# A change to a kernel

A Trainium2 kernel in raw Bass. Each change is traced through the code before it is run; then its result is given, and at the end why.

## The inputs

From the reference program:

~~~python
D_MODEL = 1024
BATCH = 1
SEQ = 512
DEPTH = 1
DEC_BATCH = 8
DEC_SEQ = 4
PAST_LEN = 256
PAGE_SIZE = 128
GDN_HEADS = 8
GDN_HEAD_DIM = 64
GDN_WIDTH = GDN_HEADS * GDN_HEAD_DIM
CONV_WIDTH = 4
CONV_DIM = 3 * GDN_WIDTH
GDN_CHUNK = 64
FOX_HEADS = 8
FOX_HEAD_DIM = 64
FOX_WIDTH = FOX_HEADS * FOX_HEAD_DIM
Q_BLOCK = 128
N_EXPERTS = 64
N_GROUPS = 8
TOPK_GROUPS = 4
TOP_K = 8
EXPERT_FF = 256
SHARED_FF = 256
ROUTED_SCALE = 2.5
DEEPNORM_ALPHA = (2.0 * DEPTH) ** 0.25
DEEPNORM_BETA = (8.0 * DEPTH) ** -0.25
LN_EPS = 1e-5
RMS_EPS = 1e-6
IN_SIZES = (CONV_DIM, GDN_WIDTH, GDN_HEADS, GDN_HEADS, FOX_WIDTH, FOX_WIDTH, FOX_WIDTH, FOX_HEADS, D_MODEL, D_MODEL)
N_IN = sum(IN_SIZES)
kernel_name = 'hybrid_gdn_fox_moe_deepnorm_adaln_step'
~~~

The reference program's inputs, by name, type and shape:

~~~text
x_prompt: float32 [1, 512, 1024]
x_sample: float32 [8, 4, 1024]
c_prompt: float32 [1, 1024]
c_sample: float32 [8, 1024]
cache_k: float32 [1, 20, 128, 8, 64]
cache_v: float32 [1, 20, 128, 8, 64]
cache_logf: float32 [1, 20, 128, 8]
state_ssm: float32 [1, 8, 8, 64, 64]
state_conv: float32 [1, 8, 3, 1536]
page_table: int32 [8, 2]
w_ada: float32 [1, 1024, 6144]
b_ada: float32 [1, 6144]
w_in: float32 [1, 1024, 5656]
conv_w: float32 [1, 4, 1536]
gdn_a_log: float32 [1, 8]
gdn_dt_bias: float32 [1, 8]
gdn_norm_g: float32 [1, 64]
fox_f_bias: float32 [1, 8]
w_branch_a: float32 [1, 512, 1024]
w_branch_b: float32 [1, 512, 1024]
w_out: float32 [1, 1024, 1024]
ln1_g: float32 [1, 1024]
ln1_b: float32 [1, 1024]
w_router: float32 [1, 1024, 64]
router_bias: float32 [1, 64]
w_gate: float32 [1, 64, 1024, 256]
w_up: float32 [1, 64, 1024, 256]
w_down: float32 [1, 64, 256, 1024]
ws_gate: float32 [1, 1024, 256]
ws_up: float32 [1, 1024, 256]
ws_down: float32 [1, 256, 1024]
ln2_g: float32 [1, 1024]
ln2_b: float32 [1, 1024]
~~~

## The kernel

This version passes the check below. Parts that the changes do not touch are left out, as marked.

~~~python
import numpy as np
import concourse.bass as bass
from concourse import mybir
F32 = mybir.dt.float32
I32 = mybir.dt.int32
U32 = mybir.dt.uint32
ALU = mybir.AluOpType
ACT = mybir.ActivationFunctionType
AX = mybir.AxisListType
P = 128
D = 1024
KD = D // P
SEQ = 512
DB, DS = 8, 4
NS_TOK = DB * DS
PT = SEQ // P
NT = PT + 1
TOK = SEQ + NS_TOK
HALF = TOK // 2
TOKS = [P] * PT + [NS_TOK]
H, HD = 8, 64
W = H * HD
CW = W // P
CONV, CT = 4, 3 * W // P
E, GRP, TOPG, TOPK = 64, 8, 4, 8
# ... lines 26 to 29 left out
SCALE = HD ** -0.5
# ... lines 31 to 38 left out
LC = 768
# ... lines 40 to 45 left out
UNITS, LOADS = [], []
def segments(size, *loads_rows):
    owner = [load for load, rows in loads_rows for _ in range(rows // size)]
    return [(slice(size * i, size * i + size), load) for i, load in enumerate(owner)]
# ... lines 50 to 74 left out
class Tick:
    live = []
    def __init__(self, nc, name):
        self.sem, self.n = nc.alloc_semaphore(name), 0
        Tick.live.append(self)
    def inc(self, ins, by=1):
        ins.then_inc(self.sem, by)
        self.n += by
        return self.n
# ... lines 84 to 87 left out
def build(nc, A, O):
    Tick.live.clear()
    sb = nc.alloc_sbuf_tensor("arena", [P, 53200], F32)
    bank = [nc.alloc_psum_tensor(f"bank{i}", [P, 512], F32) for i in range(8)]
# ... lines 92 to 107 left out
    def done(tick, ins):
        nc.vector.wait_ge(tick.sem, tick.inc(ins))
# ... lines 110 to 128 left out
    E8 = const(H, P, p=H)
    E8_all = at(c - H * P, H, P)
    E8_odd = E8_all[64:64 + H]
# ... lines 132 to 138 left out
    bias24, nega, normg = const(24), const(H), const(HD)
    sm, beta, gdec, logf = const(NT, 24), const(NT, H), const(NT, H), const(NT, H)
    nF = const(TOK, p=H)
    nF_all = at(c - TOK, TOK)
    nF_odd = nF_all[64:64 + H]
# ... lines 144 to 203 left out
    def modulate(dve, g):
        step = chained(dve, vch)
        for kk in range(4 * g, 4 * g + 4):
            run = hT[:, kk, 0:SEQ]
            step(nc.vector.tensor_scalar(run, run, modT[:, KD + kk, 0:1], modT[:, kk, 0:1], ALU.mult, ALU.add))
        seqs = hT[:, 4 * g:4 * g + 4, SEQ:TOK].rearrange("p k (b t) -> p k b t", b=DB)
        by = lambda k0: modT[:, k0 + 4 * g:k0 + 4 * g + 4, 1:DB + 1].unsqueeze(3).to_broadcast([P, 4, DB, DS])
        step(nc.vector.tensor_tensor(seqs, seqs, by(KD), ALU.mult))
        done(hT_done, nc.vector.tensor_tensor(seqs, seqs, by(0), ALU.add))
    def mod_product(pe, i, out):
        w = arrived(pe, i)
        for k in range(KD):
            q = slice(QUAD * (k % 4), QUAD * (k % 4) + QUAD)
            mm = nc.tensor.matmul(out[q, :], cT[:, k, :], w[:, k, :], start=k < 4, stop=k >= 4)
        return mm
    with nc.Block() as block:
        @block.gpsimd
        def _(pool):
# ... lines 222 to 245 left out
            step(pool.memset(nF_all, 0.0))
            step(pool.memset(E8_all, 0.0))
            for one_of in (E8, E8_odd):
# ... lines 249 to 260 left out
        def _(act):
# ... lines 262 to 267 left out
            for t in range(NT):
                n = TOKS[t]
                for half in range(2):
                    act.wait_ge(xT_mm.sem, 2 * t + half + 1)
                    src = bank[4 + (2 * t + half) % 4][:, 0:4 * n].rearrange("p (k n) -> p k n", k=4)
                    xT_sb.inc(nc.scalar.copy(hT[:, 4 * half:4 * half + 4, t * P:t * P + n], src))
# ... lines 274 to 277 left out
            small.inc(act.dma_start(normg, A["gdn_norm_g"].broadcast_to([P, HD])), 16)
# ... lines 279 to 281 left out
        def _(pe):
# ... lines 283 to 291 left out
            def modT_product(i):
                pe.wait_ge(mod_sb.sem, i + 1)
                for k in range(4):
                    cols = slice(512 * MOD_ORDER[i] + P * k, 512 * MOD_ORDER[i] + P * k + P)
# ... lines 296 to 366 left out
    QUARTERS = [(slice(QUAD * q, QUAD * q + QUAD), slice(P * q, P * q + P)) for q in range(4)]
    def sample_major(out, lhs, w):
        for k in range(KD):
            for rows, cols in QUARTERS:
                mm = nc.tensor.matmul(out[rows, 0:P], lhs[:, k, SEQ:TOK], w[:, k, cols], start=k == 0, stop=k == KD - 1)
# ... lines 372 to 377 left out
    def keep_warm(out, n):
        for _ in range(n):
            nc.tensor.matmul(out, ident, ident, start=True, stop=True)
    with nc.Block() as block:
        @block.tensor
        def _(pe):
# ... lines 384 to 404 left out
            def values(t):
                pe.wait_ge(fk_sb.sem, t // 2 + 1)
                fv_mm.inc(token_major(bank[t].ap(), t, hT, w, slice(0, W)) if t < PT else sample_major(bank[t], hT, w))
            def gates(t):
                pe.wait_ge(fk_sb.sem, CW)
                sm_mm.inc(token_major(bank[7][0:TOKS[t], 24 * t:24 * t + 24], t, hT, w24, slice(0, 24)))
# ... lines 411 to 440 left out
            keep_warm(bank[7][:, P:2 * P], 7)
# ... lines 442 to 447 left out
        def _(act):
# ... lines 449 to 453 left out
            def take_values(t):
                act.wait_ge(fv_mm.sem, t + 1)
                for rows, cols in QUARTERS if t == PT else [(slice(0, P), slice(0, W))]:
                    ins = nc.scalar.copy(v_tm[0:TOKS[t], t, cols], bank[t][rows, 0:cols.stop - cols.start])
# ... lines 458 to 470 left out
            step(nc.scalar.mul(nF[:, 0:SEQ], bank[5][0:H, :], -1.0))
            step(nc.scalar.mul(nF_odd[:, 0:SEQ], bank[5][0:H, :], -1.0))
            nF_sb.inc(nc.scalar.mul(nF[:, SEQ:TOK], bank[6][0:H, 0:NS_TOK], -1.0))
        @block.vector
        def _(dve):
# ... lines 476 to 485 left out
            step(nc.vector.tensor_tensor(sm[:, 0:PT, :], src, b24(P).to_broadcast([P, PT, 24]), ALU.add))
# ... lines 487 to 492 left out
            lf_done.inc(nc.vector.scalar_tensor_tensor(logf, sm[:, :, 16:24], 0.0, spt[:, 2, :, 16:24], ALU.min, ALU.subtract))
            step(nc.vector.scalar_tensor_tensor(gdec, sm[:, :, 8:16], 0.0, spt[:, 2, :, 8:16], ALU.max, ALU.add))
            step(nc.vector.scalar_tensor_tensor(gdec, gdec, -1.0, nega.unsqueeze(1).to_broadcast([P, NT, H]), ALU.mult, ALU.mult))
# ... lines 496 to 510 left out
    PRE = CONV - 1 + SEQ
# ... lines 512 to 514 left out
    post, post_s = [at(X0 + 10616, SEQ), at(X0 + 4096, SEQ)], at(7680, CT, NS_TOK)
# ... lines 516 to 559 left out
    def gate_z(pe, t, part, ring):
# ... lines 561 to 566 left out
        for k in range(2 * part, 2 * part + 2):
            for rows, cols in QUARTERS if t == PT else [(slice(0, P), slice(0, W))]:
# ... lines 569 to 584 left out
    def conv_in(act, m, half):
        run, seqs = windows(pre[m % 2])
        src = filled(act, ("in", m, half))
        if half == 0:
            if m >= 2:
                act.wait_ge(conv_sum.sem, m - 1)
            read(("in", m, 0), nc.scalar.copy(run[:, CONV - 1:CONV - 1 + HALF], src[:, 0:HALF]))
            return
        step = chained(act, ach)
        step(nc.scalar.copy(run[:, CONV - 1 + HALF:PRE], src[:, 0:SEQ - HALF]))
        step(nc.scalar.copy(seqs[:, :, 0:CONV - 1], histT[:, m, 0:NH].rearrange("p (b i) -> p b i", b=DB)))
        read(("in", m, 1), nc.scalar.copy(seqs[:, :, CONV - 1:], src[:, SEQ - HALF:HALF].rearrange("p (b t) -> p b t", b=DB)))
# ... lines 597 to 600 left out
    def conv_tanh(act, m):
# ... lines 602 to 604 left out
        ach.inc(nc.scalar.activation(conv_e[:, 0:SEQ], post[m % 2], ACT.Tanh))
        conv_th.inc(nc.scalar.activation(conv_e[:, SEQ:TOK], post_s[:, m, :], ACT.Tanh))
    def conv_gate(dve, m):
        step = chained(dve, vch)
        dve.wait_ge(conv_th.sem, m + 1)
        step(nc.vector.scalar_tensor_tensor(post[m % 2], conv_e[:, 0:SEQ], 1.0, post[m % 2], ALU.add, ALU.mult))
        done(conv_act, nc.vector.scalar_tensor_tensor(post_s[:, m, :], conv_e[:, SEQ:TOK], 1.0, post_s[:, m, :], ALU.add, ALU.mult))
    def conv_part(dve, m, i):
        step = chained(dve, vch)
# ... lines 614 to 616 left out
        if i == 0:
# ... lines 618 to 622 left out
            step(nc.vector.tensor_copy(cnew[:, m, 0:CONV - 1], run[:, SEQ:PRE]))
            step(nc.vector.tensor_copy(cnew[:, m, CONV - 1:].rearrange("p (b i) -> p b i", b=DB), seqs[:, :, DS:]))
            step(nc.vector.tensor_scalar(out, run[:, 0:SEQ], wi, None, ALU.mult))
            step(nc.vector.tensor_scalar(outs, seqs[:, :, 0:DS], wi, None, ALU.mult))
        else:
            step(nc.vector.scalar_tensor_tensor(out, run[:, i:i + SEQ], wi, out, ALU.mult, ALU.add))
# ... lines 629 to 641 left out
    with nc.Block() as block:
        @block.tensor
        def _(pe):
            def scores(j):
# ... lines 646 to 648 left out
                n, low, high = P * (t + 1), slice(0, HD), slice(HD, P)
# ... lines 650 to 652 left out
                nc.tensor.matmul(odd, E8_all[high, h + 1, :], nF_all[high, 0:n], start=True, stop=False)
                s_mm.inc(nc.tensor.matmul(even, E8_all[low, h, :], nF_all[low, 0:n], start=False, stop=True))
# ... lines 655 to 677 left out
            for j, (t, h) in enumerate(JOBS):
# ... lines 679 to 689 left out
                for s in range(t + 1):
                    mm = nc.tensor.matmul(bank[4][:, h * HD:(h + 1) * HD], probT[j % 2][:, s, :],
                                          v_tm[:, s, h * HD:(h + 1) * HD], start=s == 0, stop=s == t)
# ... lines 693 to 695 left out
            keep_warm(bank[0][:, 0:P], 4)
            out_transposes(PT - 1)
            keep_warm(bank[0][:, 0:P], 6)
# ... lines 699 to 720 left out
        def _(dve):
            step = chained(dve, vch)
            def normalise(t):
# ... lines 724 to 726 left out
                cols = slice(H * t, H * t + H)
                step(nc.vector.reciprocal(rinv[:, cols], rsum[:, cols]))
                src = bank[4].ap().rearrange("p (h d) -> p h d", h=H)
                o_norm.inc(nc.vector.tensor_tensor(o_rows.rearrange("p (h d) -> p h d", h=H), src,
                                                   rinv[:, cols].unsqueeze(2).to_broadcast([P, H, HD]), ALU.mult))
# ... lines 732 to 753 left out
        def _(act):
            def take_oT(t):
                src = filled(act, ("oT", t))
                read(("oT", t), nc.scalar.copy(oTb[:, :, t * P:(t + 1) * P], src.ap().rearrange("p (c n) -> p c n", c=CW)))
# ... lines 758 to 767 left out
            read("history", nc.scalar.copy(histT, src[:, 0:CT * (NH + CONV)].rearrange("p (m n) -> p m n", m=CT)))
# ... lines 769 to 771 left out
            for j, (t, h) in enumerate(JOBS):
# ... lines 773 to 778 left out
                pT_sb.inc(nc.scalar.copy(probT[j % 2][:, 0:t + 1, :].rearrange("p s n -> p (s n)"), bank[2 + j % 2][:, 0:n]))
# ... lines 780 to 789 left out
        def _(pool):
# ... lines 791 to 794 left out
            for cc in range(CW):
                for par in range(2):
                    r = slice(HD * par, HD * par + HD)
                    dst = QB[r].rearrange("p (b c t) h -> p b c t h", b=DB, c=CW)[:, :, cc, :, 2 * cc + par]
                    step(nc.gpsimd.tensor_copy(dst, fq[r, cc, SEQ:TOK].rearrange("p (b t) -> p b t", b=DB)))
# ... lines 800 to 816 left out
    with nc.Block() as block:
        @block.tensor
        def _(pe):
# ... lines 820 to 830 left out
            def score(b):
# ... lines 832 to 856 left out
                for cc in range(CW):
                    nc.tensor.matmul(new, q(cc), fk[:, cc, SEQ:TOK], start=cc == 0, stop=False)
                ss_mm.inc(nc.tensor.matmul(new, EH, nF[:, SEQ:TOK], start=False, stop=True))
# ... lines 860 to 902 left out
        def _(act):
            def take(b):
# ... lines 905 to 907 left out
                for i in range(2):
                    ins = nc.scalar.copy(kT[b % 2][:, 2 * i:2 * i + 2, :], bank[i].ap().rearrange("p (c n) -> p c n", c=2))
                    kT_sb.inc(ins) if i else ach.inc(ins)
            def take_z(t):
                n, src = TOKS[t], filled(act, ("z", t))
                for rows, cols in QUARTERS if t == PT else [(slice(0, P), slice(0, W))]:
# ... lines 914 to 931 left out
            st_sb.inc(nc.scalar.copy(oTb[:, :, SEQ:TOK], bank[4][:, 352:352 + CW * NS_TOK].rearrange("p (c n) -> p c n", c=CW)))
        @block.vector
        def _(dve):
# ... lines 935 to 947 left out
            def back(b):
# ... lines 949 to 956 left out
                so_sb.inc(nc.vector.tensor_tensor(om.rearrange("p (h d) -> p h d", h=H), bank[5][0:NS_TOK, :].rearrange(
                    "p (h d) -> p h d", h=H), MB.unsqueeze(2).to_broadcast([NS_TOK, H, HD]), ALU.mult))
# ... lines 959 to 982 left out
    GT = nF[:, 0:SEQ]
# ... lines 984 to 988 left out
    scr = nc.dram_tensor("sample_rows", (DB, H, DS, 3, HD), F32).ap()
    scr_ab = nc.dram_tensor("sample_gates", (DB, H, DS, 2), F32).ap()
    scr_o = nc.dram_tensor("sample_out", (DB, H, DS, HD), F32).ap()
# ... lines 992 to 1014 left out
    def later_piece(pe, p):
# ... lines 1016 to 1034 left out
        if kind == "raw":
            for k in range(KD):
                q = slice(QUAD * (k % 4), QUAD * (k % 4) + QUAD)
# ... lines 1038 to 1047 left out
    def later_pieces(pe, place, count):
        for p in PIECES[next_piece[0]:next_piece[0] + count]:
            later_piece(pe, p)
        next_piece[0] += count
        ends[place] = sum(q[0] != "gate" or q[4] == 1 for q in PIECES[0:next_piece[0]])
    def later_out(act, place):
        while fill_rd.n < ends[place]:
# ... lines 1055 to 1058 left out
            if p[0] == "raw":
                if p[1]:
                    act.wait_ge(fill_mm.sem, GROUP_OF[("rows", p[1] - 1)] + 1)
                fill_rd.inc(nc.scalar.copy(raw, src.ap()))
            elif p[0] == "rows":
# ... lines 1064 to 1066 left out
                fill_rd.inc(nc.scalar.copy(mrow, src[:, 0:P]))
# ... lines 1068 to 1070 left out
            else:
# ... lines 1072 to 1075 left out
                fill_rd.inc(nc.scalar.copy(stage[j % 2][:, half * HALF:(half + 1) * HALF], src[:, 0:HALF]))
# ... lines 1077 to 1079 left out
    with nc.Block() as block:
        @block.tensor
        def _(pe):
# ... lines 1083 to 1096 left out
            later_pieces(pe, "squares", 6)
            later_pieces(pe, "norms", 6)
        @block.vector
        def _(dve):
            step = chained(dve, vch)
            for t in range(NT):
                x = qkv_tm[:, t, 0:2 * W]
                step(nc.vector.tensor_tensor(tmp1, x, x, ALU.mult))
                step(nc.vector.tensor_reduce(ss[:, t, :], tmp1.rearrange("p (h d) -> p h d", d=HD), AX.X, ALU.add))
            done(sq_sum, nc.vector.tensor_scalar(ss, ss, RMS_EPS, None, ALU.add))
            dve.wait_ge(g_mm.sem, 1)
            step(nc.vector.tensor_copy(G, bank[0][:, 0:32].rearrange("p (t h) -> p t h", t=PT)))
            step(nc.vector.tensor_scalar(negG, G, -1.0, None, ALU.mult))
            step(nc.vector.tensor_copy(gs[:, 3], bank[2][:, 0:32].rearrange("p (t h) -> p t h", t=PT)))
            step(nc.vector.tensor_copy(GT, bank[1][0:H, :]))
            done(g_sb, nc.vector.tensor_tensor(kdf, bank[0][:, 32:64].rearrange("p (t h) -> p t h", t=PT), G, ALU.subtract))
            dve.wait_ge(sq_root.sem, 1)
            step(nc.vector.reciprocal(ss, ss))
            step(nc.vector.tensor_scalar(ss[:, :, 0:H], ss[:, :, 0:H], HD ** -0.5, None, ALU.mult))
            for t in reversed(range(NT)):
                x = qkv_tm[:, t, 0:2 * W].rearrange("p (h d) -> p h d", d=HD)
                step(nc.vector.tensor_tensor(x, x, ss[:, t, :].unsqueeze(2).to_broadcast([P, 2 * H, HD]), ALU.mult))
        @block.scalar
        def _(act):
            step = chained(act, ach)
            step(nc.scalar.copy(ab[:, :, 0], beta[0:NS_TOK, PT, :]))
            ab_done.inc(nc.scalar.activation(ab[:, :, 1], gdec[0:NS_TOK, PT, :], ACT.Exp))
            act.wait_ge(cn_mm.sem, 1)
            n = CONV - 1 + NH
            for i in range(3):
# ... lines 1127 to 1132 stand in the diff
            sq_root.inc(nc.scalar.activation(ss, ss, ACT.Sqrt))
            later_out(act, "norms")
        @block.sync
        def _(sp):
            load_later(sp, 1)
            sp.wait_ge(fill_mm.sem, slab_end[1])
            load_later(sp, 2)
            sp.wait_ge(ab_done.sem, 1)
            for b in range(DB):
                rows_out.inc(sp.dma_start(scr_ab[b].rearrange("h t c -> t h c"), ab[DS * b:DS * b + DS]), 16)
            sp.wait_ge(cn_sb.sem, 3)
            n = CONV - 1
            stored.inc(sp.dma_start(A["conv_prompt"][0, 0], cnew_rows[0:n, :]), 16)
            stored.inc(sp.dma_start(A["conv_sample"][0].rearrange("b i c -> (b i) c"), cnew_rows[n:n + NH, :]), 16)
            sp.wait_ge(stored.sem, stored.n)
    trT = at(X0 + 9472, 4, CW, P)
    gqT_of = [trT[:, 3], gqT_odd]
    rows_of = [at(T1 + 6912, 4, W), at(T1 + 9472, 4, W)]
    kd_of = [at(T2, W), at(T1 + 8960, W)]
    dec_of = [at(T2 + 512, H, P), at(T2 + 1536, H, P)]
    Lm_of = [at(T2 + 2560, H, P), at(X0 + 4096, H, P)]
    Tm, Um, LT = (at(T2 + 3584 + 1024 * i, H, P) for i in range(3))
    P1 = LT
    NB = P // 16
    i16, x16, p16 = (at(a, 8, 16) for a in (i16_at, x16_at, p16_at))
    n16_d = nc.dram_tensor("key_blocks", (NB, H, 16, 16), F32).ap()
    x16_d = nc.dram_tensor("key_block_inverses", (NB, H, 2, 8, 16), F32).ap()
    S = at(T2 + 6656, CW, HD)
    u = at(T2 + 6912, W)
    sS, stmp = at(T1, HD, 32), at(T1 + 2048, HD, 32)
    sx = at(X0 + 13696, DS, 3, HD)
    sab, snab = at(X0 + 13696 + 768, DS, 2), at(X0 + 13696 + 776, DS)
    sv, so, skv = at(X0 + 13696 + 784, DS, 32), at(X0 + 13696 + 912, DS, 32), at(X0 + 13696 + 1040, 32)
    in_load, s_zero = Tick(nc, "sample_state_loaded"), Tick(nc, "state_zeroed")
    r_done, tr_mm, tr_sb, kk_mm, dec_sub, dec_exp, lt_done = (Tick(nc, n) for n in (
        "scaled_rows", "gdn_T_in_psum", "gdn_T_copied", "kk_product", "decay_diffs", "decay_matrix", "LT_done"))
    lm_done, p1_mm, p1_sb, q_mm, u_sb, t_mm, t_sb = (Tick(nc, n) for n in (
        "level_blocks_copied", "LT_product", "LT_product_copied", "TLT_product", "inverse_updated", "inverse_T", "inverse_T_copied"))
    w_mm, w1_sb, w2_sb, un_mm, un_sb, od_mm, st_sb2, o_sb = (Tick(nc, n) for n in (
        "w_products", "w1_copied", "w2_copied", "state_read", "u_done", "o_product", "state_updated", "o_copied"))
    state_out, so_back = Tick(nc, "sample_state_stored"), Tick(nc, "sample_out_moved")
    i16_made, lm_zero, by_in = Tick(nc, "block_identity_made"), Tick(nc, "level_blocks_zeroed"), Tick(nc, "scales_in_psum")
    n16_out, n16_in, x16_done, x16_out, um_in = (Tick(nc, n) for n in (
# ... lines 1176 to 1181 stand in the diff
        @block.tensor
        def _(pe):
            col = lambda h: slice((h % 4) * P, (h % 4 + 1) * P)
            part_of = lambda h: slice(HD * (h % 2), HD * (h % 2) + HD)
            half_of = lambda h: slice(HD * (h // 2), HD * (h // 2) + HD)
            def keys_and_decays(t):
                rows4 = rows_of[t % 2]
                pe.wait_ge(r_done.sem, 3 * t + 2)
                srcs = [qkv_tm[:, t, W:2 * W], rows4[:, 0], qkv_tm[:, t, 0:W], rows4[:, 1]]
                for i, s in enumerate(srcs):
                    if t and i == 2:
                        pe.wait_ge(u_sb.sem, 4 * t)
                    for cc in range(CW):
                        mm = nc.tensor.transpose(bank[i][:, cc * P:(cc + 1) * P], s[:, cc * P:(cc + 1) * P], ident)
# ... lines 1196 to 1203 stand in the diff
                    r = part_of(h)
# ... lines 1205 to 1211 stand in the diff
                if t:
                    pe.wait_ge(o_sb.sem, t)
                for hb in range(2):
                    for h in range(4 * hb, 4 * hb + 4):
                        mm = nc.tensor.transpose(bank[hb][:, col(h)], Um[:, h, :], ident)
                    t_mm.inc(mm)
                for l in range(NL):
                    k = 2 * (NL * t + l)
                    pe.wait_ge(lm_done.sem, t + 1)
                    for hb in range(2):
                        pe.wait_ge(t_sb.sem, k + hb + 1)
                        for h in range(4 * hb, 4 * hb + 4):
                            mm = nc.tensor.matmul(bank[hb][:, col(h)], Lm_of[l][:, h, :], Tm[:, h, :], start=True, stop=True)
                        p1_mm.inc(mm)
                    for hb in range(2):
                        pe.wait_ge(p1_sb.sem, k + hb + 1)
                        for h in range(4 * hb, 4 * hb + 4):
                            mm = nc.tensor.matmul(bank[2 + hb][:, col(h)], P1[:, h, :], Um[:, h, :], start=True, stop=True)
                        q_mm.inc(mm)
                    if l == 0:
                        later_pieces(pe, (t, "level"), 1)
                        for hb in range(2):
                            pe.wait_ge(u_sb.sem, k + hb + 1)
                            for h in range(4 * hb, 4 * hb + 4):
                                mm = nc.tensor.transpose(bank[hb][:, col(h)], Um[:, h, :], ident)
                            t_mm.inc(mm)
            def weighted_rows(t):
                rows4 = rows_of[t % 2]
                pe.wait_ge(u_sb.sem, 2 * NL * (t + 1))
                if t < PT - 1:
                    pe.wait_ge(lt_done.sem, t + 2)
                for h in range(H):
                    nc.tensor.matmul(bank[4][:, HD * h:HD * h + HD], Um[:, h, :], rows4[:, 3, HD * h:HD * h + HD], start=True, stop=True)
                for h in range(H):
                    mm = nc.tensor.matmul(bank[5][part_of(h), (h // 2) * P:(h // 2 + 1) * P], rows4[:, 2, HD * h:HD * h + HD], Um[:, h, :],
                                          start=True, stop=True)
                w_mm.inc(mm)
                later_pieces(pe, (t, "w"), 1)
                pe.wait_ge(w1_sb.sem, t + 1)
                pe.wait_ge(w2_sb.sem, t + 1)
            def states(t, ch):
                nw2T, kd, dec, gqT = rows_of[t % 2][:, 1].rearrange("p (c n) -> p c n", c=CW), kd_of[t % 2], dec_of[t % 2], gqT_of[t % 2]
                n = 2 * t + ch
                pe.wait_ge(st_sb2.sem, n) if n else pe.wait_ge(s_zero.sem, 1)
                k = slice(64 * ch, 64 * ch + 64)
                for h in range(H):
                    r = part_of(h)
                    mm = nc.tensor.matmul(bank[3 * (h % 2)][k, half_of(h)], nw2T[r, h // 2, k], S[r, h // 2, :], start=True, stop=True)
                un_mm.inc(mm)
                later_pieces(pe, (t, "state", ch), 1)
                pe.wait_ge(un_sb.sem, 2 * n + 2)
                for h in range(H):
# ... lines 1264 to 1270 stand in the diff
            for t in range(PT):
                levels(t)
                if t + 1 < PT:
# ... lines 1274 to 1280 stand in the diff
        @block.vector
        def _(dve):
            step = chained(dve, vch)
            hd = lambda v: v.rearrange("p (h d) -> p h d", h=H)
            wide = lambda v: v.unsqueeze(2).to_broadcast([P, H, HD])
            def scaled_rows(t, i):
                q, k, v = (hd(qkv_tm[:, t, W * j:W * j + W]) for j in range(3))
                r4 = rows_of[t % 2]
                if i == 0 and t:
                    dve.wait_ge(by_in.sem, t)
                    if t >= 2:
                        dve.wait_ge(od_mm.sem, 2 * (t - 1))
                out, x, by, in_psum = ((r4[:, 0], k, beta, 2), (r4[:, 1], q, gam, 0), (r4[:, 3], v, beta, 2), (kd_of[t % 2], k, kdf, 1),
                                       (r4[:, 2], hd(r4[:, 0]), gam, 0))[i]
                ins = nc.vector.tensor_tensor(hd(out), x, wide(by[:, t, :] if t == 0 else by_psum[:, in_psum]), ALU.mult)
                step(ins) if i in (2, 3) else done(r_done, ins)
            def keys_and_decays(t):
                dec = dec_of[t % 2]
                dve.wait_ge(kk_mm.sem, t + 1)
                for i in range(2):
                    d4 = bank[i].ap().rearrange("p (h n) -> p h n", h=4)
                    done(dec_sub, nc.vector.tensor_tensor(d4, d4, decneg.unsqueeze(1).to_broadcast([P, 4, P]), ALU.add))
                dve.wait_ge(dec_exp.sem, t + 1)
                for i in range(4):
                    pair = bank[KK_BANK[i]].ap().rearrange("p (h w n) -> p h w n", h=2, w=2)
                    first = 4 * (i % 2) + i // 2
                    hs = slice(first, first + 3, 2)
                    step(nc.vector.tensor_tensor(LT[:, hs, :], pair[:, :, 0, :], dec[:, hs, :], ALU.mult))
# ... lines 1309 to 1321 stand in the diff
                    hs = slice(4 * hb, 4 * hb + 4)
                    dve.wait_ge(q_mm.sem, k + hb + 1)
                    done(u_sb, nc.vector.tensor_tensor(Um[:, hs, :], Um[:, hs, :], bank[2 + hb].ap().rearrange("p (h n) -> p h n", h=4), ALU.subtract))
            def states(t, ch):
                w1 = rows_of[t % 2][:, 0]
                n = 2 * t + ch
                k = slice(64 * ch, 64 * ch + 64)
                dve.wait_ge(un_mm.sem, n + 1)
                for par in range(2):
# ... lines 1331 to 1337 stand in the diff
            step(nc.vector.memset(Um, 0.0))
            for Lm in Lm_of:
                done(lm_zero, nc.vector.memset(Lm, 0.0))
            for i in range(2, 5):
                scaled_rows(0, i)
            keys_and_decays(0)
            dve.wait_ge(i16_made.sem, 2)
            step(nc.vector.tensor_copy(x16[:, :, 0:1], i16[:, :, 0:1]))
            block_inverses(0)
            for t in range(PT):
                q = hd(qkv_tm[:, t, 0:W])
                if t + 1 < PT:
                    scaled_rows(t + 1, 0)
                    scaled_rows(t + 1, 1)
                inverse_level(t, 0)
                if t + 1 < PT:
                    for i in range(2, 5):
                        scaled_rows(t + 1, i)
                inverse_level(t, 1)
                if t + 1 < PT:
# ... lines 1358 to 1366 stand in the diff
                    step(nc.vector.tensor_copy(q[:, par::2, :], hd(bank[1 + 3 * par][:, :])[:, 0:CW, :]))
                done(o_sb, nc.vector.tensor_tensor(qkv_tm[:, t, 0:W], qkv_tm[:, t, 0:W], bank[5].ap(), ALU.add))
                if t < PT - 1:
                    step(nc.vector.tensor_tensor(u, qkv_tm[:, t, 0:W], qkv_tm[:, t, 0:W], ALU.mult))
                    step(nc.vector.tensor_reduce(ro[:, t, :], hd(u), AX.X, ALU.add))
        @block.scalar
        def _(act):
            def keys_and_decays(t):
                dec = dec_of[t % 2]
                act.wait_ge(tr_mm.sem, t + 1)
                if t >= 2:
                    act.wait_ge(od_mm.sem, 2 * (t - 1))
                for i in range(4):
                    dst = gqT_of[t % 2] if i == 3 else trT[:, i]
                    tr_sb.inc(nc.scalar.copy(dst, bank[i].ap().rearrange("p (c n) -> p c n", c=CW)))
                later_out(act, (t, "transposes"))
                for h in range(H):
                    act.wait_ge(dec_sub.sem, 2 * t + h // 4 + 1)
                    ins = nc.scalar.activation(dec[:, h, :], bank[h // 4][:, (h % 4) * P:(h % 4 + 1) * P], ACT.Exp, bias=negG[:, t, h:h + 1])
                    dec_exp.inc(ins) if h == H - 1 else ach.inc(ins)
                if t:
# ... lines 1388 to 1394 stand in the diff
                for b in range(2):
                    rows, cols = slice(64 * b, 64 * b + 32), slice(64 * b + 32, 64 * b + 64)
                    ins = nc.scalar.copy(Lm_of[1][rows, :, cols], LT[rows, :, cols])
                    lm_done.inc(ins) if b else ach.inc(ins)
                if t == 0:
                    scales_to_psum(1)
                    later_out(act, (t, "decay"))
            def scales_to_psum(t):
                ach.inc(nc.scalar.copy(by_psum[:, 0:2], gs[:, 1:3, t, :]))
                by_in.inc(nc.scalar.copy(by_psum[:, 2], beta[:, t, :]))
            def take_T(t, l):
                k = 2 * (NL * t + l)
                for hb in range(2):
                    act.wait_ge(t_mm.sem, k + hb + 1)
                    t_sb.inc(nc.scalar.copy(Tm[:, 4 * hb:4 * hb + 4, :], bank[hb].ap().rearrange("p (h n) -> p h n", h=4)))
            def take_P1(t, l):
                k = 2 * (NL * t + l)
                for hb in range(2):
                    act.wait_ge(p1_mm.sem, k + hb + 1)
                    p1_sb.inc(nc.scalar.copy(P1[:, 4 * hb:4 * hb + 4, :], bank[hb].ap().rearrange("p (h n) -> p h n", h=4)))
            later_out(act, "state before")
            keys_and_decays(0)
            for t in range(PT):
                if 0 < t < PT - 1:
                    act.wait_ge(o_sb.sem, t)
                    scales_to_psum(t + 1)
                later_out(act, (t, "inverse back"))
                take_T(t, 0)
                take_P1(t, 0)
# ... lines 1424 to 1431 left out
                for place in ((t, "w"), (t, "state", 0), (t, "state between"), (t, "state", 1)):
# ... lines 1433 to 1436 left out
        def _(sp):
            for b in range(DB):
                for i in range(3):
                    rows_out.inc(sp.dma_start(scr[b, :, :, i].rearrange("h t d -> t h d"),
                                              qkv_tm[DS * b:DS * b + DS, PT, W * i:W * i + W].rearrange("p (h d) -> p h d", h=H)), 16)
            st = A["state_ssm"][0].rearrange("b h k v -> (b h) k v")
            sp.wait_ge(rows_out.sem, rows_out.n)
            for half in range(2):
                r = slice(64 * half, 64 * half + 64)
                in_load.inc(sp.dma_start(sS[r], st[:, :, 32 * half:32 * half + 32]), 16)
                in_load.inc(sp.dma_start(sx[r], scr.rearrange("b h t i d -> (b h) t i d")), 16)
                in_load.inc(sp.dma_start(sab[r], scr_ab.rearrange("b h t c -> (b h) t c")), 16)
            def send_later(j):
                before = max(i for i in range(j) if LATER[i][1] == LATER[j][1])
                sp.wait_ge(fill_mm.sem, slab_end[before])
                load_later(sp, j)
            def store_key_blocks(t):
                sp.wait_ge(lt_done.sem, t + 1)
                for a in range(NB):
                    b16 = slice(16 * a, 16 * a + 16)
                    n16_out.inc(sp.dma_start(n16_d[a].rearrange("h j i -> j h i"), LT[b16, :, b16]), 16)
            def load_key_blocks(t):
                sp.wait_ge(n16_out.sem, 16 * NB * (t + 1))
                for g in range(2):
                    n16_in.inc(sp.dma_start(n16[64 * g:64 * g + 64], n16_d.rearrange("a h j i -> (a h) j i")), 16)
            def move_block_inverses(t):
                sp.wait_ge(x16_done.sem, t + 1)
                for g in range(2):
                    x16_out.inc(sp.dma_start(x16_d[:, :, g].rearrange("a h r i -> (a h) r i"), x16[64 * g:64 * g + 64]), 16)
                sp.wait_ge(x16_out.sem, 32 * (t + 1))
                for a in range(NB):
                    b16 = slice(16 * a, 16 * a + 16)
# ... lines 1469 to 1476 stand in the diff
            store_key_blocks(1)
            load_key_blocks(1)
            send_later(7)
            move_block_inverses(1)
            send_later(8)
            store_key_blocks(2)
            load_key_blocks(2)
            send_later(9)
            move_block_inverses(2)
            send_later(10)
            store_key_blocks(3)
            load_key_blocks(3)
            send_later(11)
            move_block_inverses(3)
            sp.wait_ge(st_sb2.sem, 2 * PT)
            sv4 = A["ssm_prompt"][0, 0].rearrange("(c two) k v -> two k c v", two=2)
            for par in range(2):
                stored.inc(sp.dma_start(sv4[par], S[64 * par:64 * par + 64]), 16)
        @block.gpsimd
        def _(pool):
            step = chained(pool, gch)
            for g in range(2):
                half = i16[64 * g:64 * g + 64]
                step(pool.memset(half, 0.0))
                i16_made.inc(pool.affine_select(out=half, in_=half, compare_op=ALU.not_equal, fill=1.0, base=8 * g,
                                                pattern=[[1, 8], [-1, 16]], channel_multiplier=0))
            pool.wait_ge(i16_made.sem, 2)
            for t in range(NT):
                z = z_tm[:, t, :].rearrange("p (h d) -> p h d", h=H)
                step(nc.gpsimd.tensor_tensor(z, z, normg.unsqueeze(1).to_broadcast([P, H, HD]), ALU.mult))
            pool.wait_ge(in_load.sem, 96)
            for half in range(2):
                r = slice(64 * half, 64 * half + 64)
                step(nc.gpsimd.tensor_copy(sv[r], sx[r, :, 2, 32 * half:32 * half + 32]))
            step(nc.gpsimd.tensor_scalar(snab, sab[:, :, 1], -1.0, None, ALU.mult))
            over_v = lambda x: x.unsqueeze(2).to_broadcast([P, HD, 32])
            by_v = stmp.rearrange("p k v -> p v k")
            TT, TS = nc.gpsimd.tensor_tensor, nc.gpsimd.tensor_scalar
            def sum_keys(out):
                n = HD // 2
# ... lines 1517 to 1520 left out
            for t in range(DS):
# ... lines 1522 to 1527 left out
                step(TT(stmp, over_v(kt), skv.unsqueeze(1).to_broadcast([P, HD, 32]), ALU.mult))
# ... lines 1529 to 1534 left out
            for half in range(2):
                r = slice(64 * half, 64 * half + 64)
# ... lines 1537 to 1552 left out
    with nc.Block() as block:
        @block.vector
        def _(dve):
# ... lines 1556 to 1562 left out
            done(ro_sum, nc.vector.tensor_scalar(ro, ro, 1.0 / HD, RMS_EPS, ALU.mult, ALU.add))
            dve.wait_ge(ro_root.sem, 1)
            step(nc.vector.reciprocal(ro, ro))
            for t in range(NT):
# ... lines 1567 to 1569 left out
                step(nc.vector.tensor_tensor(hd(o), hd(qkv_tm[:, t, 0:W]), ro[:, t, :].unsqueeze(2).to_broadcast([P, H, HD]), ALU.mult))
                done(on_done, nc.vector.tensor_tensor(o, o, z_tm[:, t, :], ALU.mult))
        @block.tensor
        def _(pe):
# ... lines 1574 to 1585 left out
            keep_warm(bank[3][:, 0:P], 6)
        @block.scalar
        def _(act):
            act.wait_ge(ro_sum.sem, 1)
            ro_root.inc(nc.scalar.activation(ro, ro, ACT.Sqrt))
            for t in range(NT):
                n = TOKS[t]
                act.wait_ge(onT_mm.sem, t + 1)
                onT_sb.inc(nc.scalar.copy(oTa[:, :, t * P:t * P + n], bank[t % 2][:, 0:CW * n].rearrange("p (c n) -> p c n", c=CW)))
# ... lines 1595 to 1638 left out
    over_d = nc.dram_tensor("overflow_table", (OVER, 2), I32).ap()
# ... lines 1640 to 1642 left out
    def load_mod(eng, dst, i, tick):
        cols = slice(D * i, D * i + D)
# ... lines 1645 to 1653 left out
    with nc.Block() as block:
# ... lines 1655 to 1666 left out
        def _(pool):
# ... lines 1668 to 1675 left out
            step(pool.iota(tokval[:, PT, :], pattern=[[1, TOPK]], base=SEQ * TOPK, channel_multiplier=TOPK, **fl))
# ... lines 1677 to 1762 left out
        both = gate_up_slot(n)
# ... lines 1764 to 1773 left out
    def row_indices(step, slots_f, floor_f, to_rows, from_rows):
        step(nc.vector.tensor_scalar(floor_f, slots_f, 1.0 / TOPK, -0.4375, ALU.mult, ALU.add))
        step(nc.vector.tensor_scalar(floor_f, floor_f, 8388608.0, None, ALU.add))
        step(nc.vector.tensor_scalar(floor_f, floor_f, 8388608.0, None, ALU.subtract))
# ... lines 1778 to 1852 left out
    one = [(slice(0, P), 0)]
# ... lines 1854 to 1862 left out
    with nc.Block() as block:
        @block.sync
        def _(sp):
# ... lines 1866 to 1886 left out
            def late(i):
                e = sp.value_load(over_d[bass.ds(i, 1), 0:1], min_val=0, max_val=E - 1)
                row = sp.value_load(over_d[bass.ds(i, 1), 1:2], min_val=0, max_val=E * LC - P)
                sp.wait_ge(ov_turn.sem, i + 1)
                load_expert(sp, 0, e, ov_w, ov_w)
                sp.dma_start(ov_f, list_rows[bass.ds(row, P), :]).then_inc(ov_l.sem, 16)
            late_units(sp, "sp", late)
            sp.wait_ge(all_rows.sem, 1)
            for t in TAIL:
                n = TOKS[t]
                if t == PT:
                    src = y_d[SEQ * TOPK:TOK * TOPK, :].rearrange("(i q c) d -> q i (c d)", q=4, c=2)
# ... lines 1899 to 1910 left out
        def _(pe):
            def out_rows(t, *halves):
                for half in halves:
                    pe.wait_ge(wo_read.sem, 2 * (t - 1) + half + 1)
                    wo_mm.inc(token_major(bank[half].ap(), t, mT, wo[half], slice(0, 512)) if t < PT else sample_major(bank[half], mT, wo[half]))
# ... lines 1916 to 1925 left out
            def logits(t):
# ... lines 1927 to 1932 left out
                if t < PT:
                    mm = token_major(out[:, 0:E], t, hT, wr, slice(0, E))
                else:
                    for k in range(KD):
                        for q in range(4):
                            mm = nc.tensor.matmul(out[QUAD * q:QUAD * q + QUAD, 0:E], hT[:, k, SEQ:TOK], wr[:, k, :],
# ... lines 1939 to 1946 left out
            def up(t):
# ... lines 1948 to 1955 left out
                for k in range(KD):
                    for q in range(4) if t == PT else ():
                        mm = nc.tensor.matmul(out[QUAD * q:QUAD * q + QUAD, 0:P], hT[:, k, SEQ:TOK], ws[0][:, q // 2, k, P * (q % 2):P * (q % 2) + P],
# ... lines 1959 to 2141 left out
        def _(act):
# ... lines 2143 to 2153 left out
            def take_h2T(t):
                n = TOKS[t]
                for half in range(2):
                    act.wait_ge(h2T_mm.sem, 2 * t + half + 1)
                    src = bank[2 + half][:, 0:4 * n].rearrange("p (k n) -> p k n", k=4)
                    h2T_sb.inc(nc.scalar.copy(hT[:, 4 * half:4 * half + 4, t * P:t * P + n], src))
# ... lines 2160 to 2170 left out
            def shared_hiddenT(t):
# ... lines 2172 to 2176 left out
                sT_sb.inc(nc.scalar.copy(shT[:, :, 0:n], src[:, 0:2 * n].rearrange("p (k n) -> p k n", k=2)))
# ... lines 2178 to 2200 left out
            def xT_low(u):
# ... lines 2202 to 2204 left out
                nc.scalar.copy(XT[u % 2][:, 0:4, :], bank[0].ap().rearrange("p (k n) -> p k n", k=4)).then_inc(xt_a.sem, 1)
# ... lines 2206 to 2210 left out
            def y_low(u):
# ... lines 2212 to 2214 left out
                nc.scalar.copy(Yb[u % RY][:, 0:512], bank[5][:, :]).then_inc(y_a.sem, 1)
# ... lines 2216 to 2231 left out
            def late(i):
                act.wait_ge(ov_xt.sem, i + 1)
                nc.scalar.copy(XT[0][:, 0:4, :], bank[0].ap().rearrange("p (k n) -> p k n", k=4)).then_inc(ov_xa.sem, 1)
# ... lines 2235 to 2237 left out
                nc.scalar.copy(Yb[0][:, 0:512], bank[5][:, :]).then_inc(ov_ya.sem, 1)
            late_units(act, "act", late)
            def diagonals(i):
                if i >= 2:
                    act.wait_ge(sum_mm.sem, i - 1)
                if TAIL[i] == PT:
                    for c in range(2):
                        for q in range(4):
                            rows = slice(QUAD * q, QUAD * q + QUAD)
# ... lines 2247 to 2263 left out
        def _(pool):
# ... lines 2265 to 2276 left out
            def gather(u):
                if u >= RX:
                    pool.wait_ge(xt_mm.sem, 2 * (u - RX) + 2)
                col = UNITS[u][0]
                gather_rows(Xg[u % RX], from_rows[:, col:col + 1]).then_inc(g_ld[u % RX].sem, 16)
            def scatter(u):
                pool.wait_ge(y_a.sem, u + 1)
                pool.wait_ge(y_v.sem, u + 1)
                col = UNITS[u][0]
                scatter_rows(to_rows[:, col:col + 1], Yb[u % RY]).then_inc(y_out[u % RY].sem, 16)
# ... lines 2287 to 2313 left out
        def _(dve):
# ... lines 2315 to 2320 left out
            def layernorm(t):
# ... lines 2322 to 2326 left out
                for half in range(2):
                    dve.wait_ge(wo_mm.sem, 2 * t + half + 1)
                    for rows, part in QUARTERS if t == PT else [(slice(0, P), slice(0, 512))]:
                        cols = slice(512 * half + part.start, 512 * half + part.stop)
# ... lines 2331 to 2339 left out
                step(TS(r, r, stat[0:n, 12:13], stat[0:n, 13:14], ALU.subtract, ALU.mult))
# ... lines 2341 to 2351 left out
            def choose(t):
# ... lines 2353 to 2361 left out
                other, own = gsc[:, t, :].unsqueeze(1).to_broadcast([P, 8, 8]), gsc[:, t, :].unsqueeze(2).to_broadcast([P, 8, 8])
# ... lines 2363 to 2368 left out
                step(TS(rank8[:, t, :], rank8[:, t, :], 1e30, 1e30, ALU.mult, ALU.subtract))
                g8 = lambda v: v[:, t, :].rearrange("p (g e) -> p g e", g=8)
                step(TT(g8(msk), g8(sbias), rank8[:, t, :].unsqueeze(2).to_broadcast([P, 8, 8]), ALU.add))
# ... lines 2372 to 2374 left out
            def address(t):
# ... lines 2376 to 2383 left out
                else:
                    for q in range(4):
                        rows = slice(QUAD * q, QUAD * q + QUAD)
# ... lines 2387 to 2398 left out
            def shared_fold(t):
                n = TOKS[t]
                dve.wait_ge(sd_mm.sem, t + 1)
                for half in range(2):
                    cols = slice(512 * half, 512 * half + 512)
# ... lines 2404 to 2407 left out
            def totals():
                done(tot_done, TT(base, base, ebase, ALU.subtract))
            def rank_experts():
                ids, e = iotaE[0:E], iotap[0:E]
                step(STT(keyf, base[0:E], float(E), ids, ALU.mult, ALU.subtract))
                dve.wait_ge(cnt_mm.sem, 1)
                count = bank[7][0:E, E:E + 1]
                step(STT(keyp, count, float(E), e, ALU.mult, ALU.subtract))
# ... lines 2416 to 2420 left out
            def order_and_excess():
# ... lines 2422 to 2424 left out
                step(TT(excess, by_rank[:, 1:2], caps, ALU.subtract))
# ... lines 2426 to 2429 left out
            def overflow_rows():
# ... lines 2431 to 2434 left out
                step(TT(sums[:, 0:1], sums[:, 0:1], over, ALU.subtract))
                step(TS(m1s, ids, sums[:, 0:1], None, ALU.is_ge))
                step(TT(m1s, m1s, m2s, ALU.subtract))
# ... lines 2438 to 2460 left out
            def unit_indices():
                dve.wait_ge(lists_in.sem, 16)
                step(nc.vector.tensor_copy(quad, ranked[:, 0:QUAD].unsqueeze(1).to_broadcast([E, 4, QUAD])))
                done(dup_done, nc.vector.tensor_copy(twice, ranked[:, 0:64].unsqueeze(1).to_broadcast([E, 2, 64])))
                dve.wait_ge(unit_mm.sem, 1)
                got = bank[5]
                low, high, last = slice(0, 64), slice(64, P), slice(96, P)
# ... lines 2468 to 2508 left out
            def fold_beside(kind, t):
# ... lines 2510 to 2513 left out
                cols = slice(512 * half, 512 * half + 512)
# ... lines 2515 to 2556 left out
            def late(i):
# ... lines 2558 to 2562 left out
                nc.vector.tensor_scalar(ov_floor, ov_floor, 8388608.0, None, ALU.subtract).then_inc(ov_c3.sem, 1)
# ... lines 2564 to 2577 left out
            for i, t in enumerate(TAIL):
# ... lines 2579 to 2584 left out
                for half in range(2):
                    cols = slice(512 * half, 512 * half + 512)
# ... lines 2587 to 2602 left out
                step(STT(a, a, st[:, 12:13], lng2[0:n], ALU.subtract, ALU.mult))
# ... lines 2604 to 2608 left out
OUT = dict(y_prompt=(1, SEQ, D), y_sample=(DB, DS, D), k_prompt=(1, 1, SEQ, H, HD), v_prompt=(1, 1, SEQ, H, HD),
           logf_prompt=(1, 1, SEQ, H), ssm_prompt=(1, 1, H, HD, HD), conv_prompt=(1, 1, CONV - 1, 3 * W),
           k_sample=(1, DB, DS, H, HD), v_sample=(1, DB, DS, H, HD), logf_sample=(1, DB, DS, H),
           ssm_sample=(1, DB, H, HD, HD), conv_sample=(1, DB, CONV - 1, 3 * W))
# ... lines 2613 to 2626 left out
~~~

## The check

Each version is built for the chip and then run in the instruction-level simulator with its race detector on. The run must end, and the outputs must be finite and agree with the reference within bounds. A version can fail by a data race, a semaphore race, a deadlock, NaN or inf, wrong values, a read of memory that it has not written, or a refusal by the build. The simulator fills memory that was never written with NaN and refuses most reads of bytes that still belong to an earlier tile. The race detector takes semaphore waits and drains, with what follows from them, as order. Queue order serves between TensorE's matmuls and transposes, except in the row-tile case below; on another engine it does not order a compute instruction's write after an earlier compute instruction's read, whatever the distance. It also counts as data races, when nothing orders them, two engines on one PSUM bank and 32-partition quadrant, reads included; two matmuls from different row tiles of one tiling mode into one bank and quadrant; and two Pool instructions in which different Q7 cores both read or both write the same 16 partitions, the cores being counted from each operand's start partition. A wait on an engine's compute instruction covers its earlier compute instructions. Most reads of SBUF or PSUM bytes last written under another tensor's name are refused, padding included.

## Change 1, to the kernel above

~~~diff
--- before.py
+++ after.py
@@ -1127,6 +1127,7 @@
                 cn_sb.inc(nc.scalar.copy(cnew_rows[:, 512 * i:512 * i + 512], bank[3 + i][0:n, :]))
             later_out(act, "squares")
             act.wait_ge(g_sb.sem, 1)
+            step(nc.scalar.copy(nF_odd[:, 0:SEQ], bank[1][0:H, :]))
             step(nc.scalar.activation(gam, G, ACT.Exp))
             g_exp.inc(nc.scalar.activation(gs[:, 2:4], gs[:, 2:4], ACT.Exp))
             act.wait_ge(sq_sum.sem, 1)
@@ -1176,6 +1177,8 @@
         "key_blocks_stored", "key_blocks_loaded", "block_inverses_done", "block_inverses_stored", "block_inverses_loaded"))
     S_kept, ro = at(T1 + 4096, CW, HD), at(T1 + 12216, NT, H)
     by_psum = bank[5][:, P:P + 3 * H].rearrange("p (i h) -> p i h", h=H)
+    xp = bank[2][:, 0:128].rearrange("p (r i) -> p r i", r=8)
+    xp_made = Tick(nc, "block_identity_in_psum")
     NL = 2
     KK_BANK = (2, 3, 4, 5)
     with nc.Block() as block:
@@ -1196,8 +1199,9 @@
                 tr_mm.inc(mm)
                 later_pieces(pe, (t, "transposes"), 1)
                 pe.wait_ge(tr_sb.sem, 4 * t + 2)
-                for h in range(H):
-                    nc.tensor.matmul(bank[h // 4][:, col(h)], E8[:, h, :], GT[:, t * P:(t + 1) * P], start=True, stop=True)
+                for i in range(H):
+                    h, half = (i // 2, slice(0, HD)) if i % 2 == 0 else (4 + i // 2, slice(HD, P))
+                    nc.tensor.matmul(bank[h // 4][:, col(h)], E8_all[half, h, :], nF_all[half, t * P:(t + 1) * P], start=True, stop=True)
                 pe.wait_ge(tr_sb.sem, 4 * t + 4)
                 pe.wait_ge(r_done.sem, 3 * t + 3)
                 for h in range(H):
@@ -1205,7 +1209,7 @@
                     mm = nc.tensor.matmul(bank[KK_BANK[2 * (h % 2) + h // 4]][:, 256 * (h // 2 % 2):256 * (h // 2 % 2) + 256], trT[r, 0, h // 2, :],
                                           trT[r, 1:3, h // 2, :], start=True, stop=True)
                 kk_mm.inc(mm)
-                later_pieces(pe, (t, "decay"), 15 if t == 0 else 4)
+                later_pieces(pe, (t, "decay"), 14 if t == 0 else 4)
             def levels(t):
                 later_pieces(pe, (t, "inverse back"), 2)
                 pe.wait_ge(um_in.sem, 16 * NB * (t + 1))
@@ -1264,7 +1268,7 @@
                     c64, r = slice(HD * h, HD * h + HD), part_of(h)
                     nc.tensor.matmul(bank[1 + 3 * (h % 2)][k, half_of(h)], gqT[r, h // 2, k], S[r, h // 2, :], start=True, stop=True)
                     nc.tensor.matmul(bank[5][k, c64], dec[k, h, k], u[k, c64], start=True, stop=True)
-                    mm = nc.tensor.matmul(bank[2][r, (h // 2) * HD:(h // 2 + 1) * HD], kd[k, c64], u[k, c64], start=True, stop=True)
+                    mm = nc.tensor.matmul(bank[0][r, (h // 2) * HD:(h // 2 + 1) * HD], kd[k, c64], u[k, c64], start=True, stop=True)
                 od_mm.inc(mm)
             later_pieces(pe, "state before", 2)
             keys_and_decays(0)
@@ -1274,7 +1278,7 @@
                     keys_and_decays(t + 1)
                 weighted_rows(t)
                 states(t, 0)
-                later_pieces(pe, (t, "state between"), 3 if t + 1 < PT else 2)
+                later_pieces(pe, (t, "state between"), (4, 4, 3, 1)[t])
                 states(t, 1)
             assert next_piece[0] == len(PIECES)
             keep_warm(bank[0][:, 384:512], 9)
@@ -1309,13 +1313,14 @@
                     ins = nc.vector.tensor_tensor(dec[:, hs, :], pair[:, :, 1, :], dec[:, hs, :], ALU.mult)
                     done(lt_done, ins) if i == 3 else step(ins)
             def block_inverses(t):
+                dve.wait_ge(xp_made.sem, t + 1)
                 dve.wait_ge(n16_in.sem, 32 * (t + 1))
                 for j in range(15):
                     n = 15 - j
-                    row = (i16 if j == 0 else x16)[:, :, j:j + 1].to_broadcast([P, 8, n])
+                    row = xp[:, :, j:j + 1].to_broadcast([P, 8, n])
                     step(nc.vector.tensor_tensor(p16[:, :, 0:n], row, n16[:, j:j + 1, j + 1:16].to_broadcast([P, 8, n]), ALU.mult))
-                    ins = nc.vector.tensor_tensor(x16[:, :, j + 1:16], (i16 if j == 0 else x16)[:, :, j + 1:16], p16[:, :, 0:n], ALU.subtract)
-                    done(x16_done, ins) if j == 14 else step(ins)
+                    step(nc.vector.tensor_tensor(xp[:, :, j + 1:16], xp[:, :, j + 1:16], p16[:, :, 0:n], ALU.subtract))
+                done(x16_done, nc.vector.tensor_copy(x16[:, :, 1:16], xp[:, :, 1:16]))
             def inverse_level(t, l):
                 k = 2 * (NL * t + l)
                 for hb in range(2):
@@ -1331,7 +1336,7 @@
                     done(un_sb, nc.vector.tensor_tensor(hd(u[k])[:, par::2, :], hd(bank[3 * par][k, :])[:, 0:CW, :], hd(w1[k])[:, par::2, :], ALU.add))
                 step(nc.vector.tensor_tensor(S_kept, S, glast[:, ch, t, :].unsqueeze(2).to_broadcast([P, CW, HD]), ALU.mult))
                 dve.wait_ge(od_mm.sem, n + 1)
-                done(st_sb2, nc.vector.tensor_tensor(S, S_kept, bank[2][:, 0:256].rearrange("p (c d) -> p c d", c=CW), ALU.add))
+                done(st_sb2, nc.vector.tensor_tensor(S, S_kept, bank[0][:, 0:256].rearrange("p (c d) -> p c d", c=CW), ALU.add))
             for i in range(2):
                 scaled_rows(0, i)
             done(s_zero, nc.vector.memset(S, 0.0))
@@ -1358,9 +1363,10 @@
                     keys_and_decays(t + 1)
                 dve.wait_ge(w_mm.sem, t + 1)
                 done(w1_sb, nc.vector.tensor_copy(rows_of[t % 2][:, 0], bank[4].ap()))
+                if t + 1 < PT:
+                    step(nc.vector.memset(Um, 0.0))
                 states(t, 0)
                 if t + 1 < PT:
-                    step(nc.vector.memset(Um, 0.0))
                     block_inverses(t + 1)
                 states(t, 1)
                 for par in range(2):
@@ -1388,7 +1394,9 @@
                     later_out(act, (t, "decay"))
                 act.wait_ge(lt_done.sem, t + 1)
                 if t == 0:
+                    act.wait_ge(i16_made.sem, 2)
                     act.wait_ge(lm_zero.sem, 2)
+                xp_made.inc(nc.scalar.copy(xp, i16))
                 for b in range(4):
                     rows, cols = slice(32 * b, 32 * b + 16), slice(32 * b + 16, 32 * b + 32)
                     ach.inc(nc.scalar.copy(Lm_of[0][rows, :, cols], LT[rows, :, cols]))
@@ -1469,8 +1477,8 @@
                     um_in.inc(sp.dma_start(Um[b16, :, b16], x16_d[a].rearrange("h g r i -> (g r) h i")), 16)
             send_later(3)
             store_key_blocks(0)
+            load_key_blocks(0)
             send_later(4)
-            load_key_blocks(0)
             send_later(5)
             move_block_inverses(0)
             send_later(6)
~~~

### Trace

**Step 1. Inventory.**
- H1: ScalarE copies `bank[1][0:H, :]` into `nF_odd[:, 0:SEQ]` after `g_sb`.
- H2: new view `xp` of `bank[2][:, 0:128]`, new tick `xp_made`.
- H3: the decay matmuls use `E8_all[half]` and `nF_all[half]`, 64 rows each, in a new head order, banks 0 and 1.
- H4: (0,"decay") pieces go from 15 to 14.
- H5: the state product `kd * u` moves from bank 2 to bank 0, columns 0:256.
- H6: "state between" pieces go from 3,3,3,2 to 4,4,3,1.
- H7: `block_inverses` works in `xp` and copies to `x16` at its end.
- H8: the state update reads `bank[0][:, 0:256]`.
- H9: memset of `Um` comes before `states(t, 0)`.
- H10: ScalarE fills `xp` from `i16` after `lt_done`, and waits `i16_made` at t=0.
- H11: `load_key_blocks(0)` goes before `send_later(4)`.

**Step 2. H1 and H3, operands.** Are all 128 partitions of `nF_all` and `E8_all` defined? `pool.memset(nF_all, 0.0)` and `pool.memset(E8_all, 0.0)` cover them. Rows 0:8 receive `GT` from VectorE, and rows 64:72 receive the same bank 1 rows by the new copy. `E8` and `E8_odd` are filled by one loop. The 56 other rows of each half contribute zero, provided no unprinted line reuses them. The product therefore equals the old one for each h. The ScalarE read of bank 1 follows `act.wait_ge(g_sb.sem, 1)`, incremented after VectorE's `GT` copy, so those two do not collide. PE reads the newly copied `nF_odd` only in the following block. Which banks the "norms" pieces use is not printed.

**Step 3. H3, row tiles.** i=0 gives h=0 low, i=1 gives h=4 high, i=2 gives h=1 low, and i=7 gives h=7 high. Heads 0..3 all go to bank 0 from rows 0:64, heads 4..7 all to bank 1 from rows 64:128. No bank gets both tiles. The preceding transposes are separated by `pe.wait_ge(tr_sb.sem, 4 * t + 2)`. The VectorE add of `decneg` waits `kk_mm`, which comes later on PE.

**Step 4. H4 and H6, counts.** Old total 15+3+3+3+2 = 26; new total 14+4+4+3+1 = 26. `assert next_piece[0] == len(PIECES)` still holds. For t=0, PE does 14 plus 2 pieces at the "decay" and "inverse back" places before waiting `um_in`, where it did 17. Could `send_later(5)` wait on a slab end that has moved behind that wait? `slab_end` and `LATER` are left out, so this stays unresolved and carries no verdict.

**Step 5. H2, H7 and H10, `xp`.** Who uses bank 2 around it? At t=0, kk writes bank 2, VectorE reads it for i=0 of the pair loop, `lt_done` follows, then ScalarE writes `xp`, then `xp_made` = 1. VectorE waits `xp_made >= t + 1`, so there is no overlap. PE's next bank 2 write in `levels(0)` is the q product, behind `um_in`, which depends on `x16_done`, the last reader. For t+1=1, the transposes into bank 2 wait `u_sb` 4t, and ScalarE fills `xp` after `lt_done` 2. PE's own matmuls in `weighted_rows` and `states`, the later pieces apart, then write banks 4, 5, 0, 3, 1; with H5 none of them touches bank 2. That is what H5 buys.

Operands: each VectorE instruction has one PSUM tensor (`xp`) and one SBUF tensor (`n16` or `p16`), fp32, which the Trainium skill's "PSUM — Partial Sum Buffer" page permits. `n` runs 15, 14, ..., 1; column 15 is updated last at j=14. Column 0 of `x16` was set by the kept `tensor_copy(x16[:, :, 0:1], ...)`, and the final copy fills 1:16. The values match the old recurrence.

**Step 6. H9.** `weighted_rows(t)` reads `Um` and then increments `w_mm`; VectorE waits `w_mm >= t + 1` before the memset. The `um_in` DMAs for t+1 follow `x16_done`, later on VectorE. This is closed.

**Step 7. H11.** `load_key_blocks(0)` waits 16·8 on `n16_out`, all issued just above it on the same queue. It needs nothing from `send_later(4)`.

**Step 8. H5, inside the loop.** Bank 0 now has two uses in `states`. n=0: even heads of the state read write `bank[0][0:64, 0:256]` from row tile 0; VectorE reads it and raises `un_sb`; PE waits `un_sb >= 2`, then writes `bank[0][r, ...]`. n=1: the state read writes partitions 64:128 of bank 0 from row tile 0, and the update product comes from row tile 64. `pe.wait_ge(un_sb.sem, 2 * n + 2)` stands between them. Before n=1's state read, `pe.wait_ge(st_sb2.sem, 1)` covers VectorE's read of the product. For n=2, `levels(1)` begins with a wait on `o_sb` 1, which follows `st_sb2` 2 on VectorE, so its transposes into bank 0 are safe. `keys_and_decays(1)` itself precedes `states(0, ·)` on PE, so its bank 0 use is earlier.

**Step 9. H5 and H8, the last trip.** n=7 (t=3, ch=1). PE ends with eight matmuls into bank 0, `od_mm.inc(mm)` reaching 8. What follows on PE? The loop is over; the printed lines are `assert next_piece[0] == len(PIECES)` and then `keep_warm(bank[0][:, 384:512], 9)`. `keep_warm` holds only `nc.tensor.matmul(out, ident, ident, ...)`, without a wait. So nine matmuls write bank 0 on all four quadrants directly after the increment.

VectorE does `dve.wait_ge(od_mm.sem, n + 1)` and then `tensor_tensor(S, S_kept, bank[0][:, 0:256]..., ALU.add)`. That read overlaps the keep-warm writes in bank 0, all quadrants. The column ranges 0:256 and 384:512 are disjoint, but the conflict goes by bank and quadrant. Is there any edge from the read back to PE? `st_sb2` reaching 8 is waited on by the sync queue and by VectorE itself, not by PE, and PE has no `n=8` trip. Nothing orders them.

In the old text the product sat in bank 2, and VectorE's last bank 0 read was covered by `un_sb` 16, which PE waited on; keep-warm was then clear. The move removed that separation.

**Step 10. Weighing.** The piece schedule in Step 4 has unseen lines and shows no fault. Values, shapes and the new `xp` path hold. The conflict in Step 9 lacks any ordering on every schedule: PE's write to bank 0 and VectorE's read of bank 0 after `od_mm` 8. The forecast is that the race detector reports a PSUM bank conflict at the end of this block.

Verdict before the run: it fails with a data race (chance of passing: 4 in 100).

### Result

The version failed with a data race.

~~~text
PsumBankConflict: PSUM bank conflict (core 0): DVE READ(bank0) and the earlier PE WRITE(bank0) both use PSUM bank 0, partitions 0-31, and nothing orders them: the earlier instruction is PE instruction #2215 and engine DVE is only synchronized with PE instructions through #2206.
Prior Instruction I-5127 :  PE Matmult out=[dt.float32@bank0_set+384:[[512, 128], [1, 128]]] in=[dt.float32@arena_set+40448:[[53200, 128], [1, 128]], dt.float32@arena_set+40448:[[53200, 128], [1, 128]]] start_tensor_calc=True stop_tensor_calc=True tile_size=(128, 128) tile_position=(0, 0) 
Current Instruction I-5704 : DVE TensorTensor wait:S[o_product]>=8 out=[dt.float32@arena_set+52156:[[53200, 128], [1, 256]]] in=[dt.float32@arena_set+16384:[[53200, 128], [1, 256]], dt.float32@bank0_set:[[512, 128], [1, 256]]] op=AluOpType.add  update:S[state_updated]++1
~~~

## Trying a fix

Step 9 found it: the PE WRITE at bank0 offset 384, instruction #2215, is the last keep-warm matmul; the DVE READ waits o_product>=8, covering PE through #2206 only. Warming needs a bank with no outstanding reader; PE's wait for u_sb 16 already clears bank 2.

~~~diff
--- before.py
+++ after.py
@@ -1282,5 +1282,5 @@
                 states(t, 1)
             assert next_piece[0] == len(PIECES)
-            keep_warm(bank[0][:, 384:512], 9)
+            keep_warm(bank[2][:, 384:512], 9)
         @block.vector
         def _(dve):
~~~

After the last `q_mm`, VectorE's final bank 2 read raises `u_sb` to 16, and `weighted_rows(3)` waits for it; the state product no longer uses that bank. The nine matmuls therefore meet no open reader. No count or space total changes. The remaining risk is a left-out use of bank 2, or a later fault that the stop hid; both look unlikely. Chance of passing: 88 in 100.

The patched version passed the check.

The run confirms that bank 2 has no open reader at that point and that nothing else the check sees was hidden; the patched version was not run on a chip. One count in the try is off: VectorE's final bank 2 read waits for `q_mm` 15 and raises `u_sb` to 15, and the bank 3 read after it raises `u_sb` to 16. PE's wait for 16 covers both. The patch cures the fault: only the keep-warm bank moves, so no order is added and the whole change stays. Bank 3 would do as well by the printed lines, its last VectorE read being the one that raises `un_sb` to 16, which PE waits for.

## Why change 1 failed

The conflict goes by bank and 32-partition quadrant, not by column, a rule that the check states and the Trainium skill's "PSUM — Partial Sum Buffer" page gives. Before the change the closing product sat in bank 2, away from the keep-warm bank.

A chip would be harmed if the accesses overlap in time: the same page reports `PSUM_COLLISION`, status 1004 and wrong data for readers, even at disjoint columns. The corrupted read would feed the stored state `S`.

The trace in hindsight. The forecast was right, and Step 9 decided it; its counts recompute (nine matmuls, `un_sb` 16, `st_sb2` 8). Step 8 has one false fact: "`levels(1)` begins with a wait on `o_sb` 1". It begins with `later_pieces(pe, (t, "inverse back"), 2)` and the `um_in` wait; the `o_sb` wait comes next, still ahead of the bank 0 transposes. Steps 2 and 4 rested partly on left-out lines: the "norms" pieces' banks, other users of the zero rows, and `slab_end`. The patched version keeps the moved pieces, the `xp` path and the split decay matmuls and passed, so in the simulator those doubts are settled for the version as a whole.

To carry over. When a PSUM result is moved to another bank, take both the result's write and its consumer's read, and list the accesses of other engines to the same bank and quadrants that nothing orders against them, on every trip and after the last one, keep-warm matmuls included; disjoint columns do not separate them.
